# Transformer layer: gated delta rule, block attention, gated feed-forward, embedding gate

A Trainium2 kernel in raw Bass, and a series of changes to it. Each change is traced through the code, then its result is given.

The sync engine streams weights in units of two 128-row k-tiles by 512 columns through a four-slot ring, `raw`. The scalar engine copies each unit into `w_hi`, the vector engine subtracts to get `w_lo`, and the tensor engine adds three hi/lo products per k-tile into one of two alternating pairs of PSUM banks. Smaller products and transposes, called bursts, are placed by `plan` between the k-tiles of these units and use four further PSUM banks, which `post` on the other engines drains. Counted semaphores order everything: `raw_landed`, `hi_ready`, `lo_ready` and `unit_used` for the ring, `pair_free` for the pairs, `bank_full` and `bank_free` for the burst banks. The opening stage squares the two token tiles of `h`, scales them by the reciprocal root mean square and transposes them into `xT_hi` and `xT_lo`.

## The inputs

The reference program's inputs, by name, type and shape:

~~~text
x: float32 [1, 256, 2048]
p: float32 [1, 1, 256, 256]
attn_norm: float32 [1, 2048]
w_in: float32 [1, 2048, 7184]
conv_w: float32 [1, 3072, 4]
A_log: float32 [1, 8]
dt_bias: float32 [1, 8]
gdn_norm: float32 [1, 128]
q_norm: float32 [1, 128]
k_norm: float32 [1, 128]
w_o: float32 [1, 2048, 2048]
ffn_norm: float32 [1, 2048]
w_gate: float32 [1, 2048, 5632]
w_up: float32 [1, 2048, 5632]
w_down: float32 [1, 5632, 2048]
ple_norm: float32 [1, 2048]
w_ple_gate: float32 [1, 2048, 2048]
w_ple_proj: float32 [1, 256, 2048]
~~~

## The kernel

This version passes the check below. Parts that the changes do not touch are left out, as marked.

~~~python
from contextlib import ExitStack
import concourse.bass as bass
from concourse import mybir
ALU = mybir.AluOpType
ACT = mybir.ActivationFunctionType
AX_X = mybir.AxisListType.X
F32 = mybir.dt.float32
F32R = mybir.dt.float32r
P = 128
TOK = 256
NT = TOK // P
D = 2048
KT = D // P
CB = 512
FF = 5632
HEADS = 8
HG = 4
PLE = 256
CONV = 4
EPS = 1e-6
BANKS = 4
RING = 4
KU = 2
LEAD = 3
CHAN = 3 * HEADS
C_Z, C_BA, C_MOBA = 3 * HEADS * P, 4 * HEADS * P, 4 * HEADS * P + 2 * HEADS
LEVELS = 7
NEG = -1e30
UPB = KT // KU
U_PP, B_PP = 0, 0
U_QKV, B_QKV = U_PP + 4, 4
U_Z, B_Z = U_QKV + 6 * UPB, 10
U_MIX, B_MIX = U_Z + 2 * UPB, 12
U_WO, B_WO = U_MIX + 6 * UPB, 18
FF_A, FF_B = 6, 5
U_GUA, B_GUA = U_WO + 4 * UPB, 22
U_DA, B_DA = U_GUA + FF_A * 2 * UPB, 22 + 2 * FF_A
U_GUB, B_GUB = U_DA + 4 * (FF_A * 4 // KU), B_DA + 4
U_DB, B_DB = U_GUB + FF_B * 2 * UPB, B_GUB + 2 * FF_B
U_PG, B_PG = U_DB + 4 * (FF_B * 4 // KU), B_DB + 4
UNITS = U_PG + 4 * UPB
assert not any(u % RING for u in (U_QKV, U_Z, U_MIX, U_WO, U_GUA, U_DA, U_GUB, U_DB, U_PG))
QKV_BLOCKS = [(kind, half) for half in range(2) for kind in range(3)]
H2 = P // 2
SPLIT_STEPS = {f"{n}{l}" for n in "YZ" for l in range(1, LEVELS - 1)} | {f"TT{LEVELS - 2}"}
LATER = {"o_s": "o", "o_n": "o", "rest": "gcrow", "m_sq": "mT", "m_n": "mT"}
def chunk_steps(b):
    steps = ["q_tok", "k_tok", "gcrow", "v_tok", "rest", "gramQ", "gramA"]
    for l in range(1, LEVELS - 1):
        steps += [f"Y{l}", f"Z{l}"]
    steps += [f"TT{LEVELS - 2}", f"Y{LEVELS - 1}", "ZT"]
    if b % 2:
        steps += ["ks", "u", "qs", "o", "rest", "o_s", "rest", "o_n", "rest", "ogT"]
    else:
        steps += ["u", "S", "o", "rest", "o_s", "rest", "rest", "o_n", "rest", "ogT"]
    return [(s, b) for s in steps]
def plan():
    first = [("p", 0), ("gains", 0)]
    gates = [("baT", 0), ("ba", 0), ("gc", 0)]
    even, odd = chunk_steps(0) + chunk_steps(2), chunk_steps(1) + chunk_steps(3)
    lag = 2
    pairs = [(odd[i - lag:i - lag + 1] if i >= lag else []) + even[i:i + 1] for i in range(len(odd) + lag)]
    at = {u: [[], []] for u in range(UNITS)}
    for g in range(KT // 2):
        at[U_QKV - 2 + g // 2][g % 2 if g > 1 else 1].append(("x", g))
    at[U_QKV + 3][1].append(("taps", 0))
    slots = [U_QKV + n * UPB + j for n in range(3, 6) for j in range(4, UPB)] + list(range(U_Z + 4, U_WO - 4))
    for n, steps in enumerate(pairs):
        at[slots[n * len(slots) // len(pairs)]][1] += steps
    for j in range(4):
        for t in range(NT):
            u = U_MIX + (1 + j) * UPB + 2 + t
            at[u][1].append(("m_sq", 2 * j + t))
            at[u + 2][1].append(("m_n", 2 * j + t))
# ... lines 75 to 97 left out
def build(nc, A):
    FIRST, AT, BANK_OF = plan()
    with ExitStack() as ctx:
        place = [16512]
        def sb(name, shape, dtype=F32, at=None):
            size = 4
            for n in shape[1:]:
                size *= n
            where = place[0] if at is None else at
            if at is None:
                place[0] += (size + 31) // 32 * 32
            return nc.alloc_sbuf_tensor_at(name, shape, dtype, offset=where)
        def sem(name):
            return ctx.enter_context(nc.semaphore(name))
        def bank(name):
            return ctx.enter_context(nc.psum_tensor(name, [P, CB], F32))
# ... lines 114 to 119 left out
        KIB = 1024
# ... lines 121 to 127 left out
        G = [{n: sb(f"{n}{c}", [P, HG, P], at=mix + (40 + 12 * c + 2 * i) * KIB) for i, n in enumerate(names)}
# ... lines 129 to 168 left out
        NROW = 3 * KT + 3
        rows = sb("rows", [NROW, P])
        gains = sb("gains", [P, NROW + 2])
        G_ATTN, G_FFN, G_PLE, G_GDN, G_Q, G_K = 0, KT, 2 * KT, 3 * KT, 3 * KT + 1, 3 * KT + 2
        G_QS, G_OG = NROW, NROW + 1
        convw = sb("convw", [P, CHAN * CONV])
        a_log = sb("a_log", [P, HEADS])
        dt_b = sb("dt_b", [P, HEADS])
        exp_a = sb("exp_a", [P, HEADS])
        sc = {n: sb(n, [P, NT, HEADS]) for n in ("beta", "dt_in", "dt_abs", "dt_exp", "dt_ln", "dt_sum", "g", "gc", "egc")}
        warm = sb("warm", [P, 1])
        half = sb("half", [P, 2 * HEADS])
        root = sb("root", [P, HG])
        x_ms, x_rs = (sb(n, [P, NT]) for n in ("x_ms", "x_rs"))
        x_half = [sb(f"x_half{t}", [P, 2]) for t in range(NT)]
        q_ss, q_ms, k_ss, k_ms, k_len, k_inv, k_fac, o_ss, o_ms, o_rs = (
            [sb(f"{n}{c}", [P, HG]) for c in range(2)]
            for n in ("q_ss", "q_ms", "k_ss", "k_ms", "k_len", "k_inv", "k_fac", "o_ss", "o_ms", "o_rs"))
        m_ss, m_ms, m_rs = ([sb(f"{n}{t}", [P, HG]) for t in range(NT)] for n in ("m_ss", "m_ms", "m_rs"))
        nmax, psum_p, rsum = ([sb(f"{n}{i}", [P, 2]) for i in range(2)] for n in ("nmax", "psum_p", "rsum"))
        h_ss = [sb(f"h_ss{i}", [P, NT, 4]) for i in range(2)]
        h_s, h_ms, h_rs = ([sb(f"{n}{i}", [P, NT]) for i in range(2)] for n in ("h_s", "h_ms", "h_rs"))
        pair = [[bank(f"pair{i}{t}") for t in range(2)] for i in range(2)]
        bg = [bank(f"bg{i}") for i in range(BANKS)]
        raw_landed = [sem(f"raw_landed{i}") for i in range(RING)]
        hi_ready, lo_ready, unit_used = sem("hi_ready"), sem("lo_ready"), sem("unit_used")
        pair_free = [sem("pair_free0"), sem("pair_free1")]
        bank_full = [sem(f"bank_full{i}") for i in range(BANKS)]
        bank_free = [sem(f"bank_free{i}") for i in range(BANKS)]
        x_landed, p_landed = [[sem(f"x_landed{t}{q}") for q in range(2)] for t in range(NT)], sem("p_landed")
        x_again = [sem(f"x_again{n}") for n in range(4)]
        small_landed, rows_landed, ba_landed = sem("small_landed"), sem("rows_landed"), sem("ba_landed")
        masks_ready, consts_ready, out_landed = sem("masks_ready"), sem("consts_ready"), sem("out_landed")
        x_sq, x_rstd, x_scaled = [sem("x_sq0"), sem("x_sq1")], sem("x_rstd"), [sem("x_scaled0"), sem("x_scaled1")]
        taps_landed = sem("taps_landed")
        gain_s, x_hi, p_hi, ba_hi, ba_lo = sem("gain_s"), sem("x_hi"), sem("p_hi"), sem("ba_hi"), sem("ba_lo")
        tap3, taps, conv_sig = sem("tap3"), sem("taps"), sem("conv_sig")
        beta_ready, dt_dve, dt_act, g_ready, egc_ready = (
            sem(n) for n in ("beta_ready", "dt_dve", "dt_act", "g_ready", "egc_ready"))
        q_sum, q_mean, k_sq, k_sum, k_mean, len_ready, fac_ready, ftri_ready = (
            sem(n) for n in ("q_sum", "q_mean", "k_sq", "k_sum", "k_mean", "len_ready", "fac_ready", "ftri_ready"))
        gtri_ready, gap_ready, exp_ready, decay_ready, kd_ready, join_mid, tt0 = (
            sem(n) for n in ("gtri_ready", "gap_ready", "exp_ready", "decay_ready", "kd_ready", "join_mid", "tt0"))
        t_ready = [sem("t_ready0"), sem("t_ready1")]
        r_ready, o_sq, o_sum, o_rstd, o_scaled, og_ready, og_hi_ready = (
            sem(n) for n in ("r_ready", "o_sq", "o_sum", "o_rstd", "o_scaled", "og_ready", "og_hi_ready"))
        z_sig, m_sq, m_sum, m_rstd, mn_ready = (sem(n) for n in ("z_sig", "m_sq", "m_sum", "m_rstd", "mn_ready"))
        max_ready, exp_done, rsum_ready, p_ready, om_hi_ready = (
            sem(n) for n in ("max_ready", "exp_done", "rsum_ready", "p_ready", "om_hi_ready"))
        h_sq, h_sum, h_rstd, h_hi = sem("h_sq"), sem("h_sum"), sem("h_rstd"), sem("h_hi")
        gate_sig, act_hi_ready = sem("gate_sig"), sem("act_hi_ready")
        ff_full, ff_free = [sem("ff_full0"), sem("ff_full1")], [sem("ff_free0"), sem("ff_free1")]
        pg_mul, out_ready = sem("pg_mul"), sem("out_ready")
        def where(step):
            i, use = BANK_OF[step]
            return bg[i], i, use
        def wait_full(eng, step):
            _, i, use = where(step)
            eng.wait_ge(bank_full[i], use + 1)
        def wait_read(eng, step):
            _, i, use = where(step)
            eng.wait_ge(bank_free[i], use + 1)
        def read_out(step, instruction):
            instruction.then_inc(bank_free[where(step)[1]], 1)
        def halves(ap):
            return ap[:, 0:HG * H2].rearrange("p (h n) -> p h n", h=HG)
        def over_heads_half(ap):
            return ap.unsqueeze(1).to_broadcast([P, HG, H2])
        def wait_full_both(eng, step, b):
            wait_full(eng, (step, b))
            wait_full(eng, (step + "+", b))
        def heads(ap):
            return ap.rearrange("p (h n) -> p h n", h=HG)
        def over_cols(ap):
            return ap.unsqueeze(2).to_broadcast([P, HG, P])
        def over_heads(ap):
            return ap.unsqueeze(1).to_broadcast([P, HG, P])
        def wait_block(eng, last_unit):
            eng.wait_ge(unit_used, last_unit + 1)
        def wait_pair_read(eng, block):
            eng.wait_ge(pair_free[block % 2], 2 * (block // 2 + 1))
# ... lines 250 to 260 left out
        def _(sp):
            def load(u, j, w, k, col):
                if not isinstance(u, int) or u >= RING:
                    sp.wait_ge(lo_ready, u - (RING - 1))
                sp.dma_start(raw[j % RING][:], w[:, k:k + KU, bass.ds(col, CB)]).then_inc(raw_landed[j % RING], 16)
            def load_x(t):
                for q in range(2):
                    cs = slice(q * (D // 2), (q + 1) * (D // 2))
                    sp.dma_start(h[:, t, cs], x_d[:, t, cs]).then_inc(x_landed[t][q], 16)
            sp.dma_start(p_in[:], A["p"][0, 0].rearrange("(t p) n -> p t n", p=P)).then_inc(p_landed, 16)
            for b in range(4):
# ... lines 272 to 274 left out
            for j in range(6 * UPB):
                kind, half = QKV_BLOCKS[j // UPB]
                load(U_QKV + j, j, w_in, KU * (j % UPB), kind * HEADS * P + half * CB)
                if j == 2:
                    sp.dma_start(tap_rows[:], A["conv_w"][0].rearrange("(m p) j -> m (p j)", p=P)).then_inc(taps_landed, 16)
                    sp.dma_start(a_log[:], A["A_log"].to_broadcast([P, HEADS])).then_inc(small_landed, 16)
                    sp.dma_start(dt_b[:], A["dt_bias"].to_broadcast([P, HEADS])).then_inc(small_landed, 16)
# ... lines 282 to 304 left out
            for b in range(3):
                sp.wait_ge(out_ready, NT * (b + 1))
                sp.dma_start(out_d[:, :, b * CB:(b + 1) * CB], h[:, :, b * CB:(b + 1) * CB]).then_inc(out_landed, 16)
            for t in range(NT):
                sp.wait_ge(out_ready, NT * 3 + t + 1)
                sp.dma_start(out_d[:, t, 3 * CB:], h[:, t, 3 * CB:]).then_inc(out_landed, 16)
            sp.wait_ge(out_landed, 16 * (3 + NT))
        @block.gpsimd
        def _(pool):
            g = nc.gpsimd
            n = 0
            def mask(ins):
                nonlocal n
                n += 1
                ins.then_inc(masks_ready, 1)
                pool.wait_ge(masks_ready, n)
            mask(g.memset(half[:], -0.5))
            mask(g.memset(root[:], 0.5))
            mask(g.memset(ones[:], 1.0))
            mask(g.memset(ident[:], 0.0))
            g.affine_select(out=ident[:], in_=ident[:], compare_op=ALU.not_equal, fill=1.0, base=0,
                            pattern=[[-1, P]], channel_multiplier=1).then_inc(consts_ready, 1)
            def rstd(out, mid, ss, scale, eps, done, count):
                g.tensor_scalar(mid, ss, scale, eps, ALU.mult, ALU.add).then_inc(done, 1)
                pool.wait_ge(done, 2 * count + 1)
                g.tensor_tensor(out, mid, half[:, 0:mid.shape[1]], ALU.pow).then_inc(done, 1)
            for t in range(NT):
                pool.wait_ge(x_sq[t], 2)
                g.tensor_scalar(x_ms[:, t:t + 1], x_half[t][:, 0:1], x_half[t][:, 1:2], EPS, ALU.add,
                                ALU.add).then_inc(x_rstd, 1)
                pool.wait_ge(x_rstd, 2 * t + 1)
                g.tensor_tensor(x_rs[:, t:t + 1], x_ms[:, t:t + 1], half[:, 0:1], ALU.pow).then_inc(x_rstd, 1)
            mask(g.affine_select(out=triu[:], in_=ones[:], compare_op=ALU.is_ge, fill=0.0, base=0,
                                 pattern=[[1, P]], channel_multiplier=-1))
            mask(g.memset(causal[:], 0.0))
            for o in (0, 2 * P):
                mask(g.affine_select(out=causal[:, o:o + P], in_=causal[:, o:o + P], compare_op=ALU.is_ge, fill=NEG,
                                     base=0, pattern=[[-1, P]], channel_multiplier=1))
            mask(g.memset(join[:], 0.0))
            for l in range(LEVELS):
                b = 1 << l
# ... lines 346 to 362 left out
            def post(step, b):
                c, hg = b % 2, b // 2
                B = G[c]
                hs = slice(HG * hg, HG * hg + HG)
                if step == "q_tok":
                    pool.wait_ge(q_sum, b + 1)
                    g.tensor_tensor(B["Y"][:], over_heads(triu[:]), over_cols(sc["g"][:, c, hs]),
                                    ALU.mult).then_inc(gtri_ready, 1)
                elif step == "k_tok":
                    pool.wait_ge(k_mean, b + 1)
                    g.tensor_tensor(k_len[c][:], k_ms[c][:], root[:, 0:HG], ALU.pow).then_inc(len_ready, 1)
                    pool.wait_ge(fac_ready, 2 * (b + 1))
                    pool.wait_ge(q_sum, b + 1)
                    g.tensor_tensor(B["T"][:], over_heads(triu[:]), over_cols(k_fac[c][:]),
                                    ALU.mult).then_inc(ftri_ready, 1)
                elif step == "gcrow":
                    pool.wait_ge(exp_ready, b + 1)
                    pool.wait_ge(ftri_ready, b + 1)
                    g.tensor_tensor(B["Y"][:], B["Y"][:], B["T"][:], ALU.mult).then_inc(decay_ready, 1)
                    if not c:
                        wait_read(pool, ("k_tok", b))
                        pool.wait_ge(decay_ready, b + 1)
                        g.tensor_tensor(B["KD"][:], B["KD"][:], B["Y"][:, :, P - 1:P].to_broadcast([P, HG, P]),
                                        ALU.mult).then_inc(kd_ready, 1)
                elif step == "m_sq":
                    pool.wait_ge(m_sum, b + 1)
                    rstd(m_rs[c][:], m_ms[c][:], m_ss[c][:], 1.0 / P, EPS, m_rstd, b)
                elif step == "o_s":
                    pool.wait_ge(o_sum, 2 * (b + 1))
                    g.tensor_tensor(o_rs[c][:], o_ms[c][:], half[:, 0:HG], ALU.pow).then_inc(o_rstd, 1)
            pool.wait_ge(g_ready, 1)
            for u in range(U_QKV, U_WO + 1):
                for k in range(2):
                    for s in AT[u][k]:
                        post(*s)
            for i in range(2):
                pool.wait_ge(h_sum, i + 1)
                rstd(h_rs[i][:], h_ms[i][:], h_s[i][:], 1.0 / D, EPS, h_rstd, i)
        @block.tensor
        def _(pe):
            mm, tp = nc.tensor.matmul, nc.tensor.transpose
            def use(u):
                pe.wait_ge(lo_ready, u + 1)
            def k_tile(j, kk, hi, lo, banks, first, last):
                wh, wl = w_hi[j % RING][:, kk, :], w_lo[j % RING][:, kk, :]
                for t in range(NT):
                    ts = slice(t * P, t * P + P)
                    mm(banks[t][:], hi[:, ts], wh, start=first, stop=False)
                    mm(banks[t][:], hi[:, ts], wl, start=False, stop=False)
                    m = mm(banks[t][:], lo[:, ts], wh, start=False, stop=last)
                return m
            def k_tile_ba(k, bk):
                o = bk[0:2 * HEADS, 0:TOK]
                mm(o, wba_hi[:, k, :], xT_hi[:, k, :], start=(k == 0), stop=False)
                mm(o, wba_lo[:, k, :], xT_hi[:, k, :], start=False, stop=False)
                return mm(o, wba_hi[:, k, :], xT_lo[:, k, :], start=False, stop=(k == KT - 1))
            def burst(s):
# ... lines 420 to 434 left out
                    return
                bh = heads(bk[:])
                last = None
                if step == "gains":
                    pe.wait_ge(rows_landed, 16 * 6)
                    pe.wait_ge(consts_ready, 1)
                    last = tp(bk[:, 0:NROW], rows[:], ident[0:NROW, 0:NROW])
                elif step in ("x", "hA", "hB"):
                    if step == "x":
                        if b % 4 == 0:
                            pe.wait_ge(x_scaled[b // 4], NT)
                    elif b % 2 == 0:
                        block = (B_WO if step == "hA" else B_DB) + b // 2
                        wait_pair_read(pe, block)
                    for kk in range(2):
                        for t in range(NT):
                            k = 2 * b + kk
                            last = tp(bk[:, kk * TOK + t * P:kk * TOK + t * P + P], h[:, t, k * P:(k + 1) * P], ident[:])
                elif step == "p":
                    for kk in range(2):
                        for t in range(NT):
                            last = tp(bk[:, kk * TOK + t * P:kk * TOK + t * P + P], p_in[:, t, kk * P:(kk + 1) * P], ident[:])
                elif step == "taps":
                    pe.wait_ge(taps_landed, 16)
                    rows_j = tap_rows[:].rearrange("m (p j) -> m j p", j=CONV)
                    for j in range(CONV):
# ... lines 461 to 565 left out
                            "gramA": lambda: (ch[:, HEADS + hd, ts], ch[:, HEADS + hd, ts]),
                            "ks": lambda: (ch[:, HEADS + hd, ts], state[:, j, :]),
                            "qs": lambda: (ch[:, hd, ts], state[:, j, :]),
                            "u": lambda: (B["TT"][:, j, :], B["V"][:, j, :]),
                            "S": lambda: (B["KD"][:, j, :], B["T"][:, j, :]),
                            "o": lambda: (ch[:, 2 * HEADS + hd, ts], B["T"][:, j, :]),
                        }[step]()
                        last = mm(o, l, r, start=True, stop=True)
                return last
            def warm_up(count):
                for _ in range(count):
                    mm(pair[1][1][:, 0:P], ones[:], ones[:], start=True, stop=True)
            pe.wait_ge(masks_ready, 3)
            warm_up(5)
            burst(("p", 0))
            warm_up(6)
            burst(("gains", 0))
            for b in range(4):
                if b >= 2:
                    wait_pair_read(pe, B_PP + b - 2)
                use(U_PP + b)
                for k in range(KU):
                    last = k_tile(b, k, pT_hi[:, k, :], pT_lo[:, k, :], pair[b % 2], k == 0, k == KU - 1)
                    if k == KU - 1:
                        last.then_inc(unit_used, 1)
                    for s in AT[U_PP + b][k]:
                        burst(s)
            for n in range(6):
# ... lines 594 to 621 left out
                if n == 1:
                    ba.then_inc(bank_full[i], 1)
            def straight(u0, b0, blocks, per, hi_lo, behind_3=None):
                for b in range(blocks):
                    pe.wait_ge(pair_free[(b0 + b) % 2], 2 * ((b0 + b) // 2))
# ... lines 627 to 640 left out
            def mixed(b, k):
                if b == 0 and k in (0, HG):
                    for c in range(2):
                        wait_read(pe, ("ogT", k // HG * 2 + c))
                if b == 0 and k >= HEADS:
                    wait_read(pe, ("pv", k - HEADS))
                if k < HEADS:
                    return og_hi[:, k, :], og_lo[:, k, :]
                return om_hi[:, k - HEADS, :], om_lo[:, k - HEADS, :]
            straight(U_WO, B_WO, 4, UPB, mixed)
            def turn_act():
                for q in range(2):
                    for kk in range(2):
                        for t in range(NT):
                            cs = slice((2 * q + kk) * P, (2 * q + kk + 1) * P)
                            m = tp(bg[q][:, kk * TOK + t * P:kk * TOK + t * P + P], act_s[t][:, cs], ident[:])
                    m.then_inc(ff_full[q], 1)
# ... lines 658 to 677 left out
            for n, n0, ug, ud, bgt, bd in ((FF_A, 0, U_GUA, U_DA, B_GUA, B_DA), (FF_B, FF_A, U_GUB, U_DB, B_GUB, B_DB)):
# ... lines 679 to 681 left out
                def turn_last():
                    pe.wait_ge(pair_free[1], bd)
                    turn_act()
                def activations(b, k):
                    if b == 0 and k in (0, 4 * (n - 1)):
                        for q in range(2):
                            pe.wait_ge(ff_free[q], n0 + (n if k else n - 1))
                    return actT_hi[:, k, :], actT_lo[:, k, :]
                straight(ud, bd, 4, n * 4 // KU, activations, turn_last)
            def normed(b, k):
                if b == 0 and k in (0, 12):
                    for g in (range(6) if k == 0 else (6, 7)):
                        wait_read(pe, ("hB", g))
                return xT_hi[:, k, :], xT_lo[:, k, :]
            straight(U_PG, B_PG, 4, UPB, normed)
        @block.scalar
        def _(act):
# ... lines 699 to 706 left out
            def split(u, j):
                act.wait_ge(raw_landed[j % RING], (u - j % RING) * (16 // RING) + 16)
                if not isinstance(u, int) or u >= RING:
                    act.wait_ge(unit_used, u - (RING - 1))
                f(w_hi[j % RING][:], raw[j % RING][:], ACT.Copy).then_inc(hi_ready, 1)
            def post(step, b):
# ... lines 713 to 716 left out
                B = G[c]
                hs = slice(HG * hg, HG * hg + HG)
                s = (step, b)
                if step == "gains":
                    wait_full(act, s)
                    f(gains[:, 0:NROW], bk[:, 0:NROW], ACT.Copy).then_inc(gain_s, 1)
                    f(gains[:, G_OG:G_OG + 1], bk[:, G_GDN:G_GDN + 1], ACT.Copy, scale=float(P) ** 0.5).then_inc(gain_s, 1)
                    read_out(s, f(gains[:, G_QS:G_QS + 1], bk[:, G_Q:G_Q + 1], ACT.Copy, scale=float(P) ** -0.5))
                    wait_read(act, s)
                    act.wait_ge(gain_s, 2)
                elif step in ("x", "hA", "hB"):
                    col = {"x": G_ATTN, "hA": G_FFN, "hB": G_PLE}[step]
                    wait_full(act, s)
                    for kk in range(2):
                        k = 2 * b + kk
                        f(xT_hi[:, k, :], bk[:, kk * TOK:(kk + 1) * TOK], ACT.Copy,
                          scale=gains[:, col + k:col + k + 1]).then_inc(x_hi, 1)
                elif step == "p":
                    wait_full(act, s)
                    f(pT_hi[:].rearrange("p k n -> p (k n)"), bk[:], ACT.Copy).then_inc(p_hi, 1)
                elif step == "taps":
                    wait_full(act, s)
# ... lines 739 to 743 left out
                elif step == "ba":
# ... lines 745 to 749 left out
                    act.wait_ge(dt_dve, 2)
                    f(sc["dt_exp"][:], sc["dt_abs"][:], ACT.Exp, scale=-1.0).then_inc(dt_act, 1)
                    act.wait_ge(dt_act, 2)
                    f(sc["dt_ln"][:], sc["dt_exp"][:], ACT.Ln, bias=1.0).then_inc(dt_act, 1)
# ... lines 754 to 759 left out
                elif step == "k_tok":
# ... lines 761 to 763 left out
                    else:
                        f(B["AT"][:], bh, ACT.Square).then_inc(k_sq, 1)
                        read_out(s, f(B["KD"][:], bh, ACT.Copy))
                elif step == "gcrow":
# ... lines 768 to 783 left out
                elif step == "o":
                    wait_read(act, s)
                    f(B["Y"][:], B["V"][:], ACT.Square).then_inc(o_sq, 1)
                elif step == "ogT":
                    wait_full(act, s)
                    f(og_hi[:, hs, ts], bh, ACT.Copy, scale=gains[:, G_OG:G_OG + 1]).then_inc(og_hi_ready, 1)
                elif step == "m_sq":
                    j = b // 2
# ... lines 792 to 794 left out
                    else:
                        act.wait_ge(m_sum, b - 1)
                    f(sq[c][:], pair[(B_MIX + j) % 2][c][:], ACT.Square).then_inc(m_sq, 1)
                elif step == "mT":
                    wait_full(act, s)
# ... lines 800 to 803 left out
                elif step == "sc":
                    act.wait_ge(max_ready, 2 * (b + 1))
                    f(pr[c][:, 0:P], pr[c][:, 0:P], ACT.Exp, bias=nmax[c][:, 0:1],
                      accum_out=psum_p[c][:, 0:1]).then_inc(exp_done, 1)
                    f(pr[c][:, P:3 * P], pr[c][:, P:3 * P], ACT.Exp, bias=nmax[c][:, 1:2],
                      accum_out=psum_p[c][:, 1:2]).then_inc(exp_done, 1)
                elif step == "pT":
                    wait_full(act, s)
                    read_out(s, f(prT[c], bk[:, 0:3 * P], ACT.Copy))
                elif step == "pv":
                    wait_full(act, s)
                    f(om_hi[:, b, :], bk[:, 0:TOK], ACT.Copy).then_inc(om_hi_ready, 1)
            def pp_end(b):
                wait_block(act, U_PP + b)
                f(pp[:, 0, b * CB:(b + 1) * CB], pair[b % 2][0][:], ACT.Copy).then_inc(pair_free[b % 2], 1)
            post("p", 0)
            split(0, 0)
            split(1, 1)
            post("gains", 0)
            def x_square(t, q):
                act.wait_ge(x_landed[t][q], 16)
                junk_x = (x_junk, x_junk2)[t - q][:, q * (D // 2):(q + 1) * (D // 2)]
                f(junk_x, h[:, t, q * (D // 2):(q + 1) * (D // 2)], ACT.Square, scale=float(D) ** -0.5,
                  accum_out=x_half[t][:, q:q + 1]).then_inc(x_sq[t], 1)
            x_square(0, 0)
            split(2, 2)
            pp_end(0)
            x_square(1, 0)
            x_square(1, 1)
            split(3, 3)
            pp_end(1)
            split(4, 0)
            post("x", 0)
            pp_end(2)
            act.wait_ge(x_rstd, 4)
            f(h[:, 1, D // 2:D], h[:, 1, D // 2:D], ACT.Copy, scale=x_rs[:, 1:2]).then_inc(x_scaled[1], 1)
            post("x", 1)
            split(5, 1)
            for g in range(2, 4):
                post("x", g)
            pp_end(3)
            def conv(n, u):
                kind, half = QKV_BLOCKS[n]
                wait_block(act, U_QKV + n * UPB + UPB - 1)
                if n:
                    wait_pair_read(act, B_QKV + n - 1)
                for m in range(4):
                    t0 = kind * HEADS + 4 * half + m
                    cs = slice(m % 2 * TOK, (m % 2 + 1) * TOK)
                    f(mn[m // 2][:, cs], pair[n % 2][m // 2][:, cs], ACT.Copy,
                      scale=convw[:, t0 * CONV + CONV - 1:t0 * CONV + CONV]).then_inc(tap3, 1)
                split(u, u)
                for q in range(2):
                    act.wait_ge(taps, n * 12 + (10 + 2 * q))
                    f(sq[q][:], mn[q][:], ACT.Sigmoid).then_inc(conv_sig, 1)
            def z_end(b):
                wait_block(act, U_Z + (b + 1) * UPB - 1)
                wait_pair_read(act, B_Z + b - 1)
                for t in range(NT):
                    f(sq[t][:], pair[(B_Z + b) % 2][t][:], ACT.Sigmoid).then_inc(z_sig, 1)
            split(U_QKV + LEAD - 1, LEAD - 1)
            for n in range(6):
                for j in range(UPB):
# ... lines 867 to 872 left out
                    if n == 0 and j == UPB - 1:
                        act.wait_ge(ba_landed, 16)
                        f(wba_hi[:], wba_raw[:], ACT.Copy).then_inc(ba_hi, 1)
                        wait_read(act, ("taps", 0))
                    if n == 2 and j in (1, 5):
# ... lines 878 to 881 left out
            def mix_end(b):
                wait_block(act, U_MIX + b * UPB + UPB - 1)
                n = B_MIX + b
                for t in range(NT):
                    f(mv[:, t, (b - 4) * CB:(b - 3) * CB], pair[n % 2][t][:], ACT.Copy).then_inc(pair_free[n % 2], 1)
            def res_end(last_unit, i, n):
                wait_block(act, last_unit)
                bno = (B_WO if i == 0 else B_DB) + n
                wait_pair_read(act, bno)
                for t in range(NT):
                    f(junk[:], h[:, t, n * CB:(n + 1) * CB], ACT.Square, accum_out=h_ss[i][:, t, n:n + 1]).then_inc(h_sq, 1)
                    act.wait_ge(h_sq, 8 * i + 2 * n + t + 1)
            for u in range(U_Z, U_GUA):
# ... lines 895 to 901 left out
                if u == U_WO + 5:
                    for s in (("pv", HEADS - 2), ("pv", HEADS - 1), ("ogT", 2), ("ogT", 3)):
                        wait_read(act, s)
                    for n in range(4):
                        cs = slice(n * CB, (n + 1) * CB)
                        act.dma_start(h[:, :, cs], x_d[:, :, cs]).then_inc(x_again[n], 16)
                if U_WO - 2 * UPB <= u < U_WO and (u + 1 - U_MIX) % UPB == 0:
                    mix_end((u - U_MIX) // UPB)
                elif U_WO <= u < U_GUA and (u + 1 - U_WO) % UPB == 0:
                    res_end(u, 0, (u - U_WO) // UPB)
            def turned(n, kt):
                for q in range(2):
                    act.wait_ge(ff_full[q], n + 1)
                    act.wait_ge(h_rstd, 2)
                    f(actT_hi[:, bass.ds(kt + 2 * q, 2), :], bg[q][:].rearrange("p (k n) -> p k n", k=2),
                      ACT.Copy).then_inc(act_hi_ready, 1)
            def gate_up(i, u0, b0, n0, peeled):
                for j in range(2 * UPB):
# ... lines 920 to 926 left out
                    if j == UPB - 1:
# ... lines 928 to 930 left out
                        for t in range(NT):
                            f(gate_s[t][:], pair[0][t][:], ACT.Sigmoid, scale=h_rs[0][:, t:t + 1]).then_inc(gate_sig, 1)
            for n, n0, ug, ud, bgt in ((FF_A, 0, U_GUA, U_DA, B_GUA), (FF_B, FF_A, U_GUB, U_DB, B_GUB)):
                gate_up(0, ug, bgt, n0, True)
# ... lines 935 to 968 left out
        def _(dve):
            v = nc.vector
            def split(u, j):
                dve.wait_ge(hi_ready, u + 1)
                v.tensor_tensor(w_lo[j % RING][:], raw[j % RING][:], w_hi[j % RING][:].bitcast(F32),
                                ALU.subtract).then_inc(lo_ready, 1)
            hi_base = {"x": 0, "hA": KT, "hB": 2 * KT}
            def flip(out, tile):
                return v.transpose(out[:].rearrange("p h n -> p (h n)"), tile[:].rearrange("p h n -> p (h n)"))
            def post(step, b):
# ... lines 979 to 982 left out
                B = G[c]
# ... lines 984 to 1103 left out
                elif step == "o_s":
# ... lines 1105 to 1107 left out
                    dve.wait_ge(o_sum, 2 * b + 1)
                    v.tensor_tensor(o_ms[c][:], o_ss[c][:], q_ms[c][:], ALU.add).then_inc(o_sum, 1)
                elif step == "o_n":
                    dve.wait_ge(o_rstd, b + 1)
# ... lines 1112 to 1115 left out
                elif step == "m_sq":
                    n = B_MIX + b // 2
                    dve.wait_ge(m_sq, b + 1)
                    if b >= 2:
                        wait_full(dve, ("mT", b - 2))
                    v.tensor_copy(mn[c][:], pair[n % 2][c][:]).then_inc(pair_free[n % 2], 1)
                    v.reduce_sum(m_ss[c][:], heads(sq[c][:]), AX_X).then_inc(m_sum, 1)
                elif step == "m_n":
# ... lines 1124 to 1133 left out
                elif step == "sc":
# ... lines 1135 to 1139 left out
                    for q, (lo, up) in enumerate(((0, P), (P, 3 * P))):
                        v.tensor_reduce(nmax[c][:, q:q + 1], pr[c][:, lo:up], AX_X, ALU.max, negate=True).then_inc(max_ready, 1)
                    dve.wait_ge(exp_done, 2 * (b + 1))
                    v.reciprocal(rsum[c][:], psum_p[c][:]).then_inc(rsum_ready, 1)
                    dve.wait_ge(rsum_ready, b + 1)
                    v.tensor_scalar(pr[c][:, 0:P], pr[c][:, 0:P], rsum[c][:, 0:1], None, ALU.mult)
                    v.tensor_scalar(pr[c][:, P:3 * P], pr[c][:, P:3 * P], rsum[c][:, 1:2], None, ALU.mult).then_inc(p_ready, 1)
                elif step == "pv":
                    dve.wait_ge(om_hi_ready, b + 1)
                    read_out(s, v.tensor_tensor(om_lo[:, b, :], bk[:, 0:TOK], om_hi[:, b, :].bitcast(F32), ALU.subtract))
            def pp_end(b):
                wait_block(dve, U_PP + b)
                v.tensor_copy(pp[:, 1, b * CB:(b + 1) * CB], pair[b % 2][1][:]).then_inc(pair_free[b % 2], 1)
            post("p", 0)
            split(0, 0)
            split(1, 1)
            a, b = slice(0, D // 2), slice(D // 2, D)
            dve.wait_ge(x_landed[0][1], 16)
            v.tensor_tensor_reduce(x_junk2[:, b], h[:, 0, b], h[:, 0, b], 1.0 / D, 0.0, ALU.mult, ALU.add,
                                   x_half[0][:, 1:2]).then_inc(x_sq[0], 1)
            pp_end(0)
            split(2, 2)
            dve.wait_ge(x_rstd, 2)
            v.tensor_scalar(h[:, 0, a], h[:, 0, a], x_rs[:, 0:1], None, ALU.mult).then_inc(x_scaled[0], 1)
            v.tensor_scalar(h[:, 0, b], h[:, 0, b], x_rs[:, 0:1], None, ALU.mult).then_inc(x_scaled[1], 1)
            pp_end(1)
            dve.wait_ge(x_rstd, 4)
            v.tensor_scalar(h[:, 1, a], h[:, 1, a], x_rs[:, 1:2], None, ALU.mult).then_inc(x_scaled[0], 1)
            split(3, 3)
            split(4, 0)
            pp_end(2)
            for g in range(2):
                post("x", g)
            split(5, 1)
            for g in range(2, 4):
                post("x", g)
            pp_end(3)
            def conv(n, u):
                kind, half = QKV_BLOCKS[n]
                done = 0
                for tap in (2, 1, 0):
                    if tap == 0:
                        split(u, u)
                    sh = CONV - 1 - tap
                    for m in range(4):
                        t0 = kind * HEADS + 4 * half + m
                        if tap == 2:
                            dve.wait_ge(tap3, n * 4 + (m // 2 * 2 + 2))
                        else:
                            dve.wait_ge(taps, n * 12 + (done - 3))
                        o = mn[m // 2][:, m % 2 * TOK + sh:(m % 2 + 1) * TOK]
                        src = pair[n % 2][m // 2][:, m % 2 * TOK:(m % 2 + 1) * TOK - sh]
                        v.scalar_tensor_tensor(out=o, in0=src, scalar=convw[:, t0 * CONV + tap:t0 * CONV + tap + 1], in1=o,
                                               op0=ALU.mult, op1=ALU.add).then_inc(taps, 1)
                        done += 1
                for q in range(2):
                    dve.wait_ge(conv_sig, n * 2 + (q + 1))
                    t0 = kind * HEADS + 4 * half + 2 * q
                    v.tensor_tensor(ch[:, t0:t0 + 2, :], mn[q][:].rearrange("p (m n) -> p m n", m=2),
                                    sq[q][:].rearrange("p (m n) -> p m n", m=2), ALU.mult).then_inc(pair_free[n % 2], 1)
            def z_end(b):
                for t in range(NT):
                    dve.wait_ge(z_sig, 2 * b + t + 1)
                    v.tensor_tensor(zg[:, t, b * CB:(b + 1) * CB], pair[(B_Z + b) % 2][t][:], sq[t][:],
                                    ALU.mult).then_inc(pair_free[(B_Z + b) % 2], 1)
# ... lines 1205 to 1220 left out
            def res_end(last_unit, i, n):
                wait_block(dve, last_unit)
                bno = (B_WO if i == 0 else B_DB) + n
                if i == 0:
                    dve.wait_ge(x_again[n], 16)
                for t in range(NT):
                    o = h[:, t, n * CB:(n + 1) * CB]
                    v.tensor_tensor(o, o, pair[bno % 2][t][:], ALU.add).then_inc(pair_free[bno % 2], 1)
                if n == 3:
                    dve.wait_ge(h_sq, 8 * (i + 1))
                    v.reduce_sum(h_s[i][:], h_ss[i][:], AX_X).then_inc(h_sum, 1)
# ... lines 1232 to 1241 left out
            def turned(n, kt):
                for q in range(2):
                    dve.wait_ge(act_hi_ready, n * 2 + (q + 1))
                    ks = bass.ds(kt + 2 * q, 2)
                    v.tensor_tensor(actT_lo[:, ks, :], bg[q][:].rearrange("p (k n) -> p k n", k=2),
                                    actT_hi[:, ks, :].bitcast(F32), ALU.subtract).then_inc(ff_free[q], 1)
# ... lines 1248 to 1268 left out
            for n, n0, ug, ud, bgt in ((FF_A, 0, U_GUA, U_DA, B_GUA), (FF_B, FF_A, U_GUB, U_DB, B_GUB)):
# ... lines 1270 to 1273 left out
                if n0 == 0:
                    for j in range(4 * per):
# ... lines 1276 to 1278 left out
                        if (j + 1) % per == 0:
                            b = j // per
                            wait_block(dve, ud + j)
                            for t in range(NT):
                                o = h[:, t, b * CB:(b + 1) * CB]
                                v.tensor_tensor(o, o, pair[b % 2][t][:], ALU.add).then_inc(pair_free[b % 2], 1)
                else:
                    for j in range(4 * per):
# ... lines 1287 to 1309 left out
_INS = ["x", "p", "attn_norm", "w_in", "conv_w", "A_log", "dt_bias", "gdn_norm", "q_norm", "k_norm",
        "w_o", "ffn_norm", "w_gate", "w_up", "w_down", "ple_norm", "w_ple_gate", "w_ple_proj"]
def kernel(**inputs):
# ... lines 1313 to 1318 left out
    for name in _INS:
        a = _np.ascontiguousarray(inputs[name])
        arrays[f"in_{name}_dram"] = a
        args[name] = nc.dram_tensor(f"in_{name}_dram", a.shape, _mybir.dt.from_np(a.dtype), kind="ExternalInput").ap()
    args["out"] = nc.dram_tensor("out_0_dram", (1, TOK, D), _mybir.dt.float32, kind="ExternalOutput").ap()
# ... lines 1324 to 1327 left out
~~~

## The check

Each version is built for the chip and then run in the instruction-level simulator with its race detector on. The run must end, and the outputs must be finite and agree with the reference within bounds. A version can fail by a data race (a PSUM bank conflict among them), a semaphore race, a deadlock, NaN or inf, wrong values, a read of memory that it has not written, or a refusal by the build. The simulator fills memory that was never written with NaN and refuses most reads of bytes that still belong to an earlier tile.

## Change 1, to the kernel above

~~~diff
--- before.py
+++ after.py
@@ -62,7 +62,8 @@
     pairs = [(odd[i - lag:i - lag + 1] if i >= lag else []) + even[i:i + 1] for i in range(len(odd) + lag)]
     at = {u: [[], []] for u in range(UNITS)}
     for g in range(KT // 2):
-        at[U_QKV - 2 + g // 2][g % 2 if g > 1 else 1].append(("x", g))
+        u, k = divmod(max(g - 1, 0), 2)
+        at[U_QKV - 1 + u if g > 1 else U_QKV - 2][k if g > 1 else 1].append(("x", g))
     at[U_QKV + 3][1].append(("taps", 0))
     slots = [U_QKV + n * UPB + j for n in range(3, 6) for j in range(4, UPB)] + list(range(U_Z + 4, U_WO - 4))
     for n, steps in enumerate(pairs):
@@ -822,9 +823,8 @@
             post("gains", 0)
             def x_square(t, q):
                 act.wait_ge(x_landed[t][q], 16)
-                junk_x = (x_junk, x_junk2)[t - q][:, q * (D // 2):(q + 1) * (D // 2)]
-                f(junk_x, h[:, t, q * (D // 2):(q + 1) * (D // 2)], ACT.Square, scale=float(D) ** -0.5,
-                  accum_out=x_half[t][:, q:q + 1]).then_inc(x_sq[t], 1)
+                f(x_junk[:, q * (D // 2):(q + 1) * (D // 2)], h[:, t, q * (D // 2):(q + 1) * (D // 2)], ACT.Square,
+                  scale=float(D) ** -0.5, accum_out=x_half[t][:, q:q + 1]).then_inc(x_sq[t], 1)
             x_square(0, 0)
             split(2, 2)
             pp_end(0)
~~~

The change moves the `("x", g)` bursts from `g` = 2 on one half-unit later in the plan, and makes every `x_square` call write its squares into `x_junk` instead of alternating with `x_junk2`. Two things are to be checked: whether successive `x_square` writes to the same half of `x_junk` are ordered, and whether the scalar and vector engines post each `("x", g)` exactly once.

`D // 2` is 1024, so `x_square(0, 0)` writes `x_junk[:, 0:1024]`, and `x_square(1, 0)` now writes the same columns; `[t - q]` had sent it to `x_junk2`. Between the two calls the scalar engine issues `split(2, 2)`, which waits for `raw_landed[2]` at 16, and `pp_end(0)`, which waits for `unit_used` at 1. Unit 0 needs `split(0, 0)`, issued before either square. The second square waits for `x_landed[1][0]`, a DMA. The first signals `x_sq[0]`, which the Pool engine awaits.

The Trainium skill's page "ScalarE: Activation LUTs" says that back-to-back ACTIVATEs overlap, so issue order does not finish the first write. The two writes race. The needed sums go to `x_half[t]` through `accum_out`, so this collision of discarded squares breaks the detector's rule and not a value the chip uses.

A second fault lies in the plan: for `g` = 3, `divmod(2, 2)` gives unit `U_QKV`, half 0, so the group gets its fixed `post("x", g)` and one driven by `AT`. Those posts follow the squares, so the squares are met first.

Verdict: it fails with a data race.

Result: the version failed with a data race.

~~~text
RaceCondition: Single-core race (core 0)
WRITE(x_junk_93) without proper synchronization with prior op WRITE(x_junk_93) which is Activation instruction #14, but this WRITE is only synchronized with Activation instructions through #13.
Prior Instruction I-7779 : ACT Activation wait:S[x_landed00]>=16 out=[dt.float32@x_junk_93_set:[[2048, 128], [1, 1024]], dt.float32@x_half0_144_set:[[2, 128], [1, 1]]] in=[dt.float32@h_102_set:[[4096, 128], [1, 1024]], 0, 0.02209708691207961, 0] func=ActivationFunctionType.Square  update:S[x_sq0]++1
Current Instruction I-7785 : ACT Activation wait:S[x_landed10]>=16 out=[dt.float32@x_junk_93_set:[[2048, 128], [1, 1024]], dt.float32@x_half1_145_set:[[2, 128], [1, 1]]] in=[dt.float32@h_102_set+2048:[[4096, 128], [1, 1024]], 0, 0.02209708691207961, 0] func=ActivationFunctionType.Square  update:S[x_sq1]++1
~~~

## Change 2, to the kernel above

~~~diff
--- before.py
+++ after.py
@@ -572,14 +572,8 @@
                         }[step]()
                         last = mm(o, l, r, start=True, stop=True)
                 return last
-            def warm_up(count):
-                for _ in range(count):
-                    mm(pair[1][1][:, 0:P], ones[:], ones[:], start=True, stop=True)
-            pe.wait_ge(masks_ready, 3)
-            warm_up(5)
-            burst(("p", 0))
-            warm_up(6)
-            burst(("gains", 0))
+            for s in FIRST:
+                burst(s)
             for b in range(4):
                 if b >= 2:
                     wait_pair_read(pe, B_PP + b - 2)
~~~

The change removes the warm-up matmuls and the tensor engine's wait on `masks_ready`, and issues the opening bursts by looping over `FIRST`. Two things are to be checked: whether the `("p", 0)` transposes still wait until `ident` and `p_in` are complete, and whether `FIRST` holds exactly the bursts that `post` drains first, in the same order.

The removed wait asked for `masks_ready` at 3. On the Pool engine each `mask(...)` adds one and waits for it, in the order `half`, `root`, `ones`, `ident`. A count of 3 means that `half`, `root` and `ones` are set, and says nothing of `ident`. `ident` is cleared fourth and completed by the `affine_select` that signals `consts_ready`, and `p_in` is signalled by `p_landed`. The wait ordered neither operand of the `("p", 0)` transposes, so deleting it takes no order from them. Since the kernel above passes, the waits that do order them stand in `burst`, among the lines left out, and the change does not touch them. `ones` stays covered for later matmuls: the gains burst has `pe.wait_ge(consts_ready, 1)`, and the Pool engine issues that `affine_select` only after `masks_ready` reaches 4.

`first = [("p", 0), ("gains", 0)]` lists the same two bursts in the order once written out. The scalar engine calls `post("p", 0)`, two splits, then `post("gains", 0)`, one drain per burst.

The deleted matmuls wrote `pair[1][1][:, 0:P]` and signalled nothing. Real work first reaches that bank in unit 1, where `k == 0` gives `start=True`; the Trainium skill's PSUM page says a first matmul clears the bits and overwrites. Nothing depended on them.

Verdict: it passes the check.

Result: the version passed the check.

## Change 3, to the kernel above

~~~diff
--- before.py
+++ after.py
@@ -62,7 +62,8 @@
     pairs = [(odd[i - lag:i - lag + 1] if i >= lag else []) + even[i:i + 1] for i in range(len(odd) + lag)]
     at = {u: [[], []] for u in range(UNITS)}
     for g in range(KT // 2):
-        at[U_QKV - 2 + g // 2][g % 2 if g > 1 else 1].append(("x", g))
+        u, k = divmod(max(g - 1, 0), 2)
+        at[U_QKV - 1 + u if g > 1 else U_QKV - 2][k if g > 1 else 1].append(("x", g))
     at[U_QKV + 3][1].append(("taps", 0))
     slots = [U_QKV + n * UPB + j for n in range(3, 6) for j in range(4, UPB)] + list(range(U_Z + 4, U_WO - 4))
     for n, steps in enumerate(pairs):
~~~

The change moves the `("x", g)` bursts from `g` = 2 on one half-unit later in the plan, leaving the engines' code as it was. Two things are to be checked: whether each group's slices of `xT_hi` and `xT_lo` are complete before the unit that reads them, and whether the fixed `post("x", g)` calls and those driven by `AT` together handle each group exactly once.

In the first block, weight unit `U_QKV + j` carries k-tiles 2`j` and 2`j` + 1, as the `load` calls show, so group `g` first serves unit 4 + `g`. The new plan puts groups 2 to 7 at unit 3 half 1, unit 4 halves 0 and 1, unit 5 halves 0 and 1, and unit 6 half 0. Group 7 is burst five units ahead of unit 11, so the plan stays ahead of its readers.

The scalar and vector engines call `post("x", g)` by name for `g` = 0 to 3, which were exactly the groups planned before `U_QKV` = 4. Groups 4 to 7 sat in units 4 and 5 and came through `AT`. For `g` = 3, `divmod(2, 2)` is (1, 0), so `("x", 3)` now sits in `AT[U_QKV][0]` and is posted again.

The second post writes `xT_hi[:, 6, :]` and `xT_hi[:, 7, :]` a second time. Its `wait_full` repeats a `bank_full` count already met before the first copy. `pp_end(3)` waits for unit 3's matmuls, which read `pT_hi` and `pT_lo`. `split(U_QKV + LEAD - 1, LEAD - 1)` waits for a weight load and for `unit_used` at 3. None of these shows the first copies finished, so the writes race, and `x_hi` receives 18 increments for the 16 `x` tiles.

Verdict: it fails with a data race.

Result: the version failed with a data race.

~~~text
RaceCondition: Single-core race (core 0)
WRITE(xT_hi_49) without proper synchronization with prior op WRITE(xT_hi_49) which is Activation instruction #31, but this WRITE is only synchronized with Activation instructions through #24.
Prior Instruction I-7812 : ACT Activation wait:S[bank_full1]>=2 out=[dt.float32r@xT_hi_49_set+1536:[[4096, 128], [1, 256]]] in=[dt.float32@bg1_set:[[512, 128], [1, 256]], 0, dt.float32@gains_125_set+6:[[53, 128], [1, 1]], 0] func=ActivationFunctionType.Copy  update:S[x_hi]++1
Current Instruction I-7823 : ACT Activation wait:S[bank_full1]>=2 out=[dt.float32r@xT_hi_49_set+1536:[[4096, 128], [1, 256]]] in=[dt.float32@bg1_set:[[512, 128], [1, 256]], 0, dt.float32@gains_125_set+6:[[53, 128], [1, 1]], 0] func=ActivationFunctionType.Copy  update:S[x_hi]++1
~~~

## Change 4, on top of change 2

~~~diff
--- before.py
+++ after.py
@@ -61,8 +61,9 @@
     lag = 2
     pairs = [(odd[i - lag:i - lag + 1] if i >= lag else []) + even[i:i + 1] for i in range(len(odd) + lag)]
     at = {u: [[], []] for u in range(UNITS)}
+    at[U_PP][1].append(("gains", 0))
     for g in range(KT // 2):
-        at[U_QKV - 2 + g // 2][g % 2 if g > 1 else 1].append(("x", g))
+        at[U_QKV - 1 + g // 4][g // 2 % 2].append(("x", g))
     at[U_QKV + 3][1].append(("taps", 0))
     slots = [U_QKV + n * UPB + j for n in range(3, 6) for j in range(4, UPB)] + list(range(U_Z + 4, U_WO - 4))
     for n, steps in enumerate(pairs):
@@ -179,8 +180,8 @@
         warm = sb("warm", [P, 1])
         half = sb("half", [P, 2 * HEADS])
         root = sb("root", [P, HG])
-        x_ms, x_rs = (sb(n, [P, NT]) for n in ("x_ms", "x_rs"))
-        x_half = [sb(f"x_half{t}", [P, 2]) for t in range(NT)]
+        x_ss, x_ms, x_rs = (sb(n, [P, NT]) for n in ("x_ss", "x_ms", "x_rs"))
+        x_half = sb("x_half", [P, 2])
         q_ss, q_ms, k_ss, k_ms, k_len, k_inv, k_fac, o_ss, o_ms, o_rs = (
             [sb(f"{n}{c}", [P, HG]) for c in range(2)]
             for n in ("q_ss", "q_ms", "k_ss", "k_ms", "k_len", "k_inv", "k_fac", "o_ss", "o_ms", "o_rs"))
@@ -199,8 +200,8 @@
         x_again = [sem(f"x_again{n}") for n in range(4)]
         small_landed, rows_landed, ba_landed = sem("small_landed"), sem("rows_landed"), sem("ba_landed")
         masks_ready, consts_ready, out_landed = sem("masks_ready"), sem("consts_ready"), sem("out_landed")
-        x_sq, x_rstd, x_scaled = [sem("x_sq0"), sem("x_sq1")], sem("x_rstd"), [sem("x_scaled0"), sem("x_scaled1")]
-        taps_landed = sem("taps_landed")
+        x_sq, x_rstd, x_scaled = [sem("x_sq0"), sem("x_sq1")], sem("x_rstd"), sem("x_scaled")
+        x_part, taps_landed = sem("x_part"), sem("taps_landed")
         gain_s, x_hi, p_hi, ba_hi, ba_lo = sem("gain_s"), sem("x_hi"), sem("p_hi"), sem("ba_hi"), sem("ba_lo")
         tap3, taps, conv_sig = sem("tap3"), sem("taps"), sem("conv_sig")
         beta_ready, dt_dve, dt_act, g_ready, egc_ready = (
@@ -329,11 +330,8 @@
                 pool.wait_ge(done, 2 * count + 1)
                 g.tensor_tensor(out, mid, half[:, 0:mid.shape[1]], ALU.pow).then_inc(done, 1)
             for t in range(NT):
-                pool.wait_ge(x_sq[t], 2)
-                g.tensor_scalar(x_ms[:, t:t + 1], x_half[t][:, 0:1], x_half[t][:, 1:2], EPS, ALU.add,
-                                ALU.add).then_inc(x_rstd, 1)
-                pool.wait_ge(x_rstd, 2 * t + 1)
-                g.tensor_tensor(x_rs[:, t:t + 1], x_ms[:, t:t + 1], half[:, 0:1], ALU.pow).then_inc(x_rstd, 1)
+                pool.wait_ge(x_sq[t], 1)
+                rstd(x_rs[:, t:t + 1], x_ms[:, t:t + 1], x_ss[:, t:t + 1], 1.0 / D, EPS, x_rstd, t)
             mask(g.affine_select(out=triu[:], in_=ones[:], compare_op=ALU.is_ge, fill=0.0, base=0,
                                  pattern=[[1, P]], channel_multiplier=-1))
             mask(g.memset(causal[:], 0.0))
@@ -441,8 +439,8 @@
                     last = tp(bk[:, 0:NROW], rows[:], ident[0:NROW, 0:NROW])
                 elif step in ("x", "hA", "hB"):
                     if step == "x":
-                        if b % 4 == 0:
-                            pe.wait_ge(x_scaled[b // 4], NT)
+                        if b == 0:
+                            pe.wait_ge(x_scaled, NT)
                     elif b % 2 == 0:
                         block = (B_WO if step == "hA" else B_DB) + b // 2
                         wait_pair_read(pe, block)
@@ -813,28 +811,23 @@
             post("p", 0)
             split(0, 0)
             split(1, 1)
+            for q in range(2):
+                act.wait_ge(x_landed[0][q], 16)
+            f(x_junk[:, :], h[:, 0, :], ACT.Square, accum_out=x_ss[:, 0:1]).then_inc(x_sq[0], 1)
             post("gains", 0)
-            def x_square(t, q):
-                act.wait_ge(x_landed[t][q], 16)
-                junk_x = (x_junk, x_junk2)[t - q][:, q * (D // 2):(q + 1) * (D // 2)]
-                f(junk_x, h[:, t, q * (D // 2):(q + 1) * (D // 2)], ACT.Square, scale=float(D) ** -0.5,
-                  accum_out=x_half[t][:, q:q + 1]).then_inc(x_sq[t], 1)
-            x_square(0, 0)
             split(2, 2)
             pp_end(0)
-            x_square(1, 0)
-            x_square(1, 1)
+            act.wait_ge(x_rstd, 2)
+            f(h[:, 0, :], h[:, 0, :], ACT.Copy, scale=x_rs[:, 0:1]).then_inc(x_scaled, 1)
+            pp_end(1)
             split(3, 3)
-            pp_end(1)
+            for g in range(2):
+                post("x", g)
+            pp_end(2)
             split(4, 0)
-            post("x", 0)
-            pp_end(2)
-            act.wait_ge(x_rstd, 4)
-            f(h[:, 1, D // 2:D], h[:, 1, D // 2:D], ACT.Copy, scale=x_rs[:, 1:2]).then_inc(x_scaled[1], 1)
-            post("x", 1)
-            split(5, 1)
             for g in range(2, 4):
                 post("x", g)
+            split(5, 1)
             pp_end(3)
             def conv(n, u):
                 kind, half = QKV_BLOCKS[n]
@@ -1147,26 +1140,26 @@
             post("p", 0)
             split(0, 0)
             split(1, 1)
-            a, b = slice(0, D // 2), slice(D // 2, D)
-            dve.wait_ge(x_landed[0][1], 16)
-            v.tensor_tensor_reduce(x_junk2[:, b], h[:, 0, b], h[:, 0, b], 1.0 / D, 0.0, ALU.mult, ALU.add,
-                                   x_half[0][:, 1:2]).then_inc(x_sq[0], 1)
             pp_end(0)
             split(2, 2)
-            dve.wait_ge(x_rstd, 2)
-            v.tensor_scalar(h[:, 0, a], h[:, 0, a], x_rs[:, 0:1], None, ALU.mult).then_inc(x_scaled[0], 1)
-            v.tensor_scalar(h[:, 0, b], h[:, 0, b], x_rs[:, 0:1], None, ALU.mult).then_inc(x_scaled[1], 1)
+            for q in range(2):
+                cs = slice(q * (D // 2), (q + 1) * (D // 2))
+                dve.wait_ge(x_landed[1][q], 16)
+                v.tensor_tensor_reduce(x_junk2[:, cs], h[:, 1, cs], h[:, 1, cs], 1.0, 0.0, ALU.mult, ALU.add,
+                                       x_half[:, q:q + 1]).then_inc(x_part, 1)
+            dve.wait_ge(x_part, 2)
+            v.tensor_tensor(x_ss[:, 1:2], x_half[:, 0:1], x_half[:, 1:2], ALU.add).then_inc(x_sq[1], 1)
             pp_end(1)
+            split(3, 3)
             dve.wait_ge(x_rstd, 4)
-            v.tensor_scalar(h[:, 1, a], h[:, 1, a], x_rs[:, 1:2], None, ALU.mult).then_inc(x_scaled[0], 1)
-            split(3, 3)
-            split(4, 0)
-            pp_end(2)
+            v.tensor_scalar(h[:, 1, :], h[:, 1, :], x_rs[:, 1:2], None, ALU.mult).then_inc(x_scaled, 1)
             for g in range(2):
                 post("x", g)
-            split(5, 1)
+            pp_end(2)
+            split(4, 0)
             for g in range(2, 4):
                 post("x", g)
+            split(5, 1)
             pp_end(3)
             def conv(n, u):
                 kind, half = QKV_BLOCKS[n]
~~~

The change plans `("gains", 0)` into unit `U_PP`, regroups the `x` bursts, and gives the scalar and vector engines one token tile each to square and scale. Two things are to be checked: whether `("gains", 0)` is burst exactly once, matching its single `post`, across `FIRST` and `AT`, and whether `x_scaled` reaches `NT` only after both tiles of `h` are fully scaled.

`first` still lists `("p", 0), ("gains", 0)`, and the version it starts from runs `for s in FIRST:` with `burst(s)`. The new `at[U_PP][1].append(("gains", 0))` makes the tensor engine burst it again after unit 0's `k == 1` matmuls. `where` reads `BANK_OF[step]`, keyed by the step, so both bursts get one bank and one use number.

The scalar engine posts gains once. Its `wait_full` asks for `use + 1`, which the first burst supplies, and three copies then read the bank. Meanwhile unit 0 needs `lo_ready` at 1, which follows from `split(0, 0)`, issued ahead of those copies. The second transpose therefore writes the bank with nothing ordering it against the reads. The Trainium skill's PSUM page says that two engines on one bank and quadrant collide and that the hardware does not arbitrate.

The scaling holds. The scalar engine adds one to `x_scaled` after `h[:, 0, :]`, behind `x_rstd` at 2; the vector engine adds one after `h[:, 1, :]`, behind 4. Two equals `NT`, awaited at `b == 0`. The doubled burst alone decides.

Verdict: it fails with a data race.

Result: the version failed with a data race.

~~~text
PsumBankConflict: PSUM bank conflict (core 0): Activation READ(bg2) and the earlier PE WRITE(bg2) both use PSUM bank 6, partitions 0-31, and nothing orders them: the earlier instruction is PE instruction #18 and engine Activation is only synchronized with PE instructions through #5. Two engines may not access one 2048-byte PSUM bank within the same 32-partition quadrant at the same time, reads included and whether or not their bytes overlap (here partitions 0-127 on PE and 0-127 on Activation): the bank is one single-ported RAM per partition and the hardware does not arbitrate. On trn2 the NEFF runs to completion and NRT reports TRAINIUM_NC_ERROR_TYPE_PSUM_COLLISION (NRT_EXEC_COMPLETED_WITH_ERR, code 1004), a colliding read can return corrupted data and a colliding Activation or DVE write is mostly dropped; measured for every pairing of a PE write, an Activation read or write and a DVE read or write in one block, clean across quadrants and across banks. Order the two with a semaphore wait, or put them on different banks. (neuron-cc's scheduler fences such pairs, in a pass concourse does not run; Tile serializes the accesses to each PSUM bank.)
[cut]
~~~
